# A change to a kernel

A Trainium2 kernel in raw Bass. Each change is traced through the code before it is run; then its result is given, and at the end why.

## The inputs

From the reference program:

~~~python
D_MODEL = 1024
BATCH = 1
SEQ = 256
DEPTH = 2
HEAD_DIM = 64
N_HEADS = D_MODEL // HEAD_DIM
D_FF = 4 * D_MODEL
DECAY_LORA = 64
AAA_LORA = 64
GATE_LORA = 160
N_SHIFT_MIX = 6
BLOCK_Q = 128
N_A_LAYERS = DEPTH // 2
N_B_LAYERS = DEPTH - N_A_LAYERS
NORM_EPS = 1e-6
GN_EPS = 64e-5
N_MIXERS = 2
NEG = -1e30
D_FF_2 = 4 * D_MODEL
RET_HEADS = 4
RET_DK = D_MODEL // RET_HEADS
RET_DV = 2 * RET_DK
RET_CHUNK = 128
RET_THETA = 10000.0
RET_IN = 2 * RET_HEADS * RET_DK + 2 * RET_HEADS * RET_DV
MOBA_HEADS = 8
MOBA_DH = D_MODEL // MOBA_HEADS
MOBA_BLOCK = 256
MOBA_TOPK = 3
MOBA_QCHUNK = 8
ROPE_THETA = 500000.0
ROPE_DIM = MOBA_DH // 4
MOBA_IN = 3 * MOBA_HEADS * MOBA_DH
_drawn_inputs = setup_inputs
def setup_inputs(seed=0):
    out = dict(first_inputs(seed))
    for name, value in second_inputs(seed + 1).items():
        if name != "x":
            out[name + "_2"] = value
    return out
def setup_inputs(seed=0):
    import zlib
    import numpy as np
    out = dict(_drawn_inputs(seed))
    spreads = {}
    factors = {'rwkv_w1': 8.0,
     'rwkv_w2': 8.0,
     'rwkv_a0': 2.977,
     'rwkv_a1': 3.052,
     'rwkv_a2': 3.171,
     'rwkv_k_k': 4.025,
     'rwkv_lnx_w': 2.787,
     'rwkv_lnx_b': 5.155,
     'kv_norm_g': 2.99,
     'k_norm_g': 5.84,
     'attn_norm_g': 5.918,
     'q_norm_g': 6.089,
     'ln_mlp_post_1_2': 2.787,
     'ln_mix_post_1_2': 2.904}
    for name, (base, spread) in spreads.items():
        noise = np.random.default_rng([zlib.crc32(name.encode()), seed]).standard_normal(out[name].shape)
        drawn = base * np.exp(spread * noise) if base else spread * noise
        out[name] = __import__('jax').numpy.asarray(drawn.astype(out[name].dtype))
    for name, factor in factors.items():
        out[name] = (out[name] * factor).astype(out[name].dtype)
    return out
~~~

## The kernel

This version passes the check below. Parts that the changes do not touch are left out, as marked.

~~~python
from contextlib import ExitStack
import numpy as np
import concourse.bass as bass
from concourse import mybir
F32 = mybir.dt.float32
F32R = mybir.dt.float32r
ACT = mybir.ActivationFunctionType
ALU = mybir.AluOpType
AXX = mybir.AxisListType.X
P = 128
D = 1024
T = 256
FF = 4096
MT = T // P
KT = D // P
RAW_RING, SPLIT_RING = 4, 2
UK, UN = 4, 512
# ... lines 18 to 34 left out
def plan():
    u0, chunk0, u, g = {}, {}, 0, 0
    readers = []
    for name, kt, nn in GEMMS:
# ... lines 39 to 43 left out
        u += nn * kt // UK
# ... lines 45 to 60 left out
TI = {t[0]: i for i, t in enumerate(TURNS)}
# ... lines 62 to 82 left out
def constants():
# ... lines 84 to 98 left out
    h = np.arange(D) // HD
# ... lines 100 to 123 left out
def build(nc, a, out):
    with ExitStack() as ctx:
        def sb(name, shape, dt=F32):
            return ctx.enter_context(nc.sbuf_tensor(name, shape, dt))
        def sem(name):
            return ctx.enter_context(nc.semaphore(name))
        X = sb("X", [P, MT, D])
        raw = sb("raw", [P, RAW_RING, UK, UN])
        whi = sb("whi", [P, SPLIT_RING, UK, UN], F32R)
        wlo = sb("wlo", [P, SPLIT_RING, UK, UN], F32R)
# ... lines 134 to 145 left out
        psum = [ctx.enter_context(nc.psum_tensor(f"bank{i}", [P, 512], F32)) for i in range(8)]
# ... lines 147 to 154 left out
        def gain(name, k):
            i = VECS.index(name)
# ... lines 157 to 159 left out
        norm_ss = small[:, 18:22].rearrange("p (m n) -> p m n", m=2)
        norm_ms, norm_rstd = small[:, 2:4], small[:, 4:6]
        norm_sd = small[:, 6:8]
        post_ss = small[:, 8:12].rearrange("p (m n) -> p m n", m=2)
        post_ms, post_sd, post_rstd = small[:, 12:14], small[:, 14:16], small[:, 16:18]
        eps_col = small[:, 22:23]
        norm_v, norm_w = small[:, 24:26], small[:, 26:28]
        bonus = small[:, 32:64]
        state_scale = small[:, 64:72]
# ... lines 169 to 174 stand in the diff
        XM = [at(6144, KT, T), at(4096, KT, T)]
        XA = at(14592, KT, T)
        w1s, a1s, g1s = at(8192, KT, LORA), at(8704, KT, LORA), at(9216, KT, GATE)
        w2s, a2s, g2a, g2b = at(10496, D), at(11520, D), at(12544, D), at(13568, D)
        QUARTER = GATE - P
        rT, kT, V, G = at(14592, KT, T), at(16640, KT, T), at(18688, MT, D), at(20736, MT, D)
        tw, ta, sga, sgb = at(22784, T), at(23040, T), at(23296, T), at(23552, T)
        k16 = kT.rearrange("p k (c t) -> p (k c) t", c=2)
# ... lines 183 to 189 left out
        Y = at(0, MT, D)
# ... lines 191 to 193 left out
        M2 = [at(14592, 4, 3, P), raw[:, 2].rearrange("p k n -> p (k n)")[:, UN:4 * UN].rearrange(
            "p (h b t) -> p h b t", h=4, b=3)]
        KB = at(9264, 4, P)
        W = at(9264, D)
# ... lines 198 to 202 left out
        BONUS = raw[:, 2].rearrange("p k (a t) -> p (k a) t", a=2)
        YQS = [raw[:, 2, 0], raw[:, 2, 0]] + [at(10496, UN)] * 2
        LNROW = raw[:, 3].rearrange("p (i k) n -> p i (k n)", i=2)
        ones, mids = at(24064, P), small[:, 104:120].unsqueeze(2)
        SPREAD = at(23040, KT, P)
        fK, fKP, fV, fQ = at(0, KT, T), at(8240, NH, T), at(12336, MT, D), at(14384, KT, T)
# ... lines 209 to 213 left out
        fO, fCAUSAL = at(22192, MT, D), at(7200, 384)
        rDEC, rCOS, rSIN = at(0, RET_H, T), at(1024, T), at(1280, T)
        rQ, rK = at(1536, RET_H, 2, T), at(7168, RET_H, 2, T)
        rV, rG = at(9216, MT, 2 * D), at(13312, MT, 2 * D)
        rA, rB = [at(17408 + 512 * i, 2, T) for i in range(2)], [at(18432 + 512 * i, 2, T) for i in range(2)]
        rPT = [at(o, 384) for o in (19456, 19840, 17408, 17792)]
        RET_BANK = [4, 6, 4, 6]
        POST = at(20224, 2, D)
        PTMP = at(22272, 2, MT, UN)
        mQ, mCOS, mSIN, mSWAP, mCAUSAL = at(0, KT, T), at(2048, T), at(2304, T), at(2560, ROPE), at(2592, 384)
        mTMP, mTMP2 = at(2976, 2, T), at(3488, 2, T)
        mK, mV = at(7168, KT, T), at(9216, MT, D)
        mRB = at(4000, T)
# ... lines 227 to 232 stand in the diff
        x_in = [sem(f"x_in{i}") for i in range(4)]
        ident_in, const_in, vecs_in, lora_in = sem("ident_in"), sem("const_in"), sem("vecs_in"), sem("lora_in")
        lnrow_in, fox_in, ret_in, moba_in = sem("lnrow_in"), sem("fox_in"), sem("ret_in"), sem("moba_in")
        post_in, out_done = sem("post_in"), sem("out_done")
        ss_done, ms_done, sd_done, rstd_done, xn_ready = (sem(n) for n in (
            "ss_done", "ms_done", "sd_done", "rstd_done", "xn_ready"))
        xn_act = sem("xn_act")
        turned, turned_hi, turned_lo, hT_ready = sem("turned"), sem("turned_hi"), sem("turned_lo"), sem("hT_ready")
        residual, eps_ready = sem("residual"), sem("eps_ready")
        row_ready, half_done = sem("row_ready"), sem("half_done")
        pss_done, pms_done, psd_done, ptmp_done = (sem(n) for n in (
            "pss_done", "pms_done", "psd_done", "ptmp_done"))
        up_done, up_low, up_sum, square_done, h_hi, h_lo = (sem(n) for n in (
            "up_done", "up_low", "up_sum", "square_done", "h_hi", "h_lo"))
        dve_step, pool_step = sem("dve_step"), sem("pool_step")
        first_mixed, first_hi, first_lo, mixed, mix_hi, mix_lo, lora1, lora1_act, lora2, lora2_read = (sem(n) for n in (
            "first_mixed", "first_hi", "first_lo", "mixed", "mix_hi", "mix_lo", "lora1", "lora1_act", "lora2", "lora2_read"))
        lw_ready, centred, exps_ready, sq_ready, sums_ready, sums_ms, sums_sd, rn_ready, rn_spread, spread_read = (
            sem(n) for n in ("lw_ready", "centred", "exps_ready", "sq_ready", "sums_ready", "sums_ms", "sums_sd",
                             "rn_ready", "rn_spread", "spread_read"))
        bonus_prod, bonus_sum, bonus_read, prepared, rho_ready, scale_ready = (sem(n) for n in (
            "bonus_prod", "bonus_sum", "bonus_read", "prepared", "rho_ready", "scale_ready"))
        pair_prod, pair_masked, half_prod, half_ready, inv_prod, inv_doubled, step_prod, doubled = (sem(n) for n in (
            "pair_prod", "pair_masked", "half_prod", "half_ready", "inv_prod", "inv_doubled", "step_prod", "doubled"))
        first_masked, level_masked, bonus_copied, bonus_turned = (sem(n) for n in (
            "first_masked", "level_masked", "bonus_copied", "bonus_turned"))
        beta_prod, beta_ready, turn_prod, ti_ready, tt_ready, corner_prod, corner_ready, p1_prod, p1_ready, \
            t12_prod, t12_ready, t22_ready = (sem(n) for n in (
                "beta_prod", "beta_ready", "turn_prod", "ti_ready", "tt_ready", "corner_prod",
                "corner_ready", "p1_prod", "p1_ready", "t12_prod", "t12_ready", "t22_ready"))
        rhs_prod, rhs_ready, sa_prod, sa_ready, y_prod, y_ready, keys_turned, keys_ready, state_prod, \
            state_ready = (sem(n) for n in (
                "rhs_prod", "rhs_ready", "sa_prod", "sa_ready", "y_prod", "y_ready",
                "keys_turned", "keys_ready", "state_prod", "state_ready"))
        kappa_ready, cleared = sem("kappa_ready"), sem("cleared")
        y_centred, y_squared, gn_ms, gn_sd, y_done, gate_ready = (sem(n) for n in (
            "y_centred", "y_squared", "gn_ms", "gn_sd", "y_done", "gate_ready"))
        wf_hi, wf_lo, f_prod, f_z, f_abs, f_ln, negc_ready, zeroed, bias_in = (sem(n) for n in (
            "wf_hi", "wf_lo", "f_prod", "f_z", "f_abs", "f_ln", "negc_ready", "zeroed", "bias_in"))
        logits, masked, maxed, expd, e_turned, pt_ready, av_prod, att_out = (sem(n) for n in (
            "logits", "masked", "maxed", "expd", "e_turned", "pt_ready", "av_prod", "att_out"))
        rope_swapped, rope_cos, roped = sem("rope_swapped"), sem("rope_cos"), sem("roped")
        rotated, scores, decayed, ret_prod, ret_ss, ret_ms, ret_sd, ret_out = (sem(n) for n in (
            "rotated", "scores", "decayed", "ret_prod", "ret_ss", "ret_ms", "ret_sd", "ret_out"))
        block = ctx.enter_context(nc.Block())
        def raw_full(u):
            return 16 * (u // RAW_RING + 1)
        @block.sync
        def _(sp):
            def load_unit(name, u, row):
                if u >= RAW_RING:
                    sp.wait_ge(lo_done, u - RAW_RING + 1)
                sp.dma_start(raw[:, u % RAW_RING].rearrange("p k n -> p (k n)"), a["w_" + name][row])\
                    .then_inc(raw_landed[u % RAW_RING], 16)
# ... lines 287 to 298 left out
            for n, dst in (("w2", w2s), ("a2", a2s)):
                for b in range(4):
                    cols, rows = slice(2 * b * P, 2 * (b + 1) * P), slice(b % 2 * LORA, (b % 2 + 1) * LORA)
                    sp.dma_start(dst[rows, cols], a[n][:, cols]).then_inc(lora_in, 16)
            sp.dma_start(g2a[:, :], a["g2a"]).then_inc(lora_in, 16)
            for b in range(4):
                cols = slice(b % 2 * UN, (b % 2 + 1) * UN)
# ... lines 306 to 308 left out
            for name, kt, nn in GEMMS:
                if kt:
                    for i in range(nn * kt // UK):
# ... lines 312 to 323 left out
                sp.wait_ge(residual, 28 + i + 1)
                sp.dma_start(out[0, m * P:(m + 1) * P, h * UN:(h + 1) * UN], X[:, m, h * UN:(h + 1) * UN])\
                    .then_inc(out_done, 16)
            sp.wait_ge(out_done, 64)
        @block.scalar
        def _(act):
            done = [0]
            def hi_unit(u):
                act.wait_ge(raw_landed[u % RAW_RING], raw_full(u))
# ... lines 333 to 338 stand in the diff
                    done[0] += 1
            def square(name, q):
                n, m, f = NORM0[TI[name]], q % 2, q // 2
                if RESIDUALS[name]:
                    act.wait_ge(residual, RESIDUALS[name])
                else:
                    act.wait_ge(x_in[q], 16)
                if q >= 2:
                    act.wait_ge(ss_done, 4 * n + q - 1)
                act.activation(JUNK[:, m], X[:, m, f * UN:(f + 1) * UN], ACT.Square,
                               accum_out=norm_ss[:, m, f:f + 1]).then_inc(ss_done, 1)
            def root(name):
                act.wait_ge(ms_done, ROOTS[name] + 1)
                act.activation(norm_sd, norm_v, ACT.Sqrt).then_inc(sd_done, 1)
            def norm_first():
# ... lines 354 to 357 left out
                for f in range(2):
                    s = slice(f * UN, (f + 1) * UN)
                    act.activation(XN[:, 1, s], X[:, 1, s], ACT.Copy, scale=norm_rstd[:, 1:2]).then_inc(xn_act, 1)
            def fetch(func, i=0):
                act.activation(small[:, i:i + 1], eps_col, func)
            def turn_hi(name, banks=None):
                i = TI[name]
                _, g, kt, _, half = TURNS[i]
                for b in banks or range(kt // 2):
# ... lines 367 to 370 left out
                    if g is None:
                        x = turn_slot(name, b)
                        act.activation(XH[:, x:x + 2], src, ACT.Copy).then_inc(turned_hi, 1)
                        continue
                    for j in range(2):
                        k = 2 * b + j
                        ins = act.activation(XH[:, half * KT + k], src[:, j], ACT.Copy, scale=gain(g, k))
                    ins.then_inc(turned_hi, 1)
            def read_chunk(name, n, put, ahead=False):
                g, kt = CHUNK0[name] + n, dict((q[0], q[1]) for q in GEMMS)[name]
                ue = U0[name] + (n + 1) * kt // UK
                hi_upto(ue + 1)
                act.wait_ge(unit_used, ue)
                if ahead:
                    hi_upto(ue + 2)
                for j in range(2):
                    put(n, j, psum[(g % 2) * 2 + j]).then_inc(acc_read["act"], 1)
            def by_feature(dst):
                return lambda n, j, b: act.activation(
                    dst[:, 4 * n + 2 * j:4 * n + 2 * j + 2], b[:, :].rearrange("p (a t) -> p a t", a=2), ACT.Copy)
            def squared_and_scaled(dst, g):
                def put(n, j, b):
                    k = 4 * n + 2 * j
                    ins = act.activation(fSQ[:, k:k + 2], b[:, :].rearrange("p (a t) -> p a t", a=2), ACT.Square)
                    if n == 1 and j == 1:
                        ins.then_inc(sq_ready, 1)
                    for e in range(2):
                        ins = act.activation(dst[:, k + e], b[:, e * T:(e + 1) * T], ACT.Copy, scale=gain(g, k + e))
                    return ins
                return put
            def by_token_plain(dst):
                return lambda n, j, b: act.activation(dst[:, j, n * UN:(n + 1) * UN], b[:, :], ACT.Copy)
            def by_token(dst, func=ACT.Copy):
                return lambda n, j, b: act.activation(dst[:, j, n * UN:(n + 1) * UN], b[:, :], func,
                                                      scale=norm_rstd[:, j:j + 1])
            def mlp(i, after):
                b, name, t0 = U0[f"mlp{i}"], f"mlp{i}", 4 * MLP_STEPS * i
                def low_half(t):
                    if t % 4 < 3:
                        act.wait_ge(up_done, (t0 + t) // 4 * 3 + t % 4 + 1)
                    else:
                        act.wait_ge(unit_used, b + (t - 3 if t > 3 else 2))
                    if t0 + t >= 4:
                        act.wait_ge(up_sum, t0 + t - 3)
                    act.activation(UPL[:, t % 4], psum[up_bank(t)][:, T:2 * T], ACT.Copy).then_inc(up_low, 1)
                def hidden_hi(t):
                    act.wait_ge(square_done, t0 + t + 1)
                    act.activation(XH[:, KT + t % 8], HID[:, t % 4], ACT.Copy).then_inc(h_hi, 1)
# ... lines 419 to 430 left out
                    hidden_hi(4 * j + 1)
                    hidden_hi(4 * j + 2)
                    hidden_hi(4 * j + 3)
                    if j:
                        hi_upto(ua + 6)
                hi_upto(b + MLP_UNITS)
                if after:
                    hi_upto(b + MLP_UNITS + 1)
# ... lines 439 to 459 stand in the diff
                act.wait_ge(sums_ms, i + 1)
                r = rn if i == 0 else frn
                act.activation(r, r, ACT.Sqrt).then_inc(sums_sd, 1)
            def attention(a0, heads, L, E, PT, name):
                for h in range(heads + 1):
                    if h < heads:
                        act.wait_ge(maxed, a0 + h + 1)
                        if h >= 2:
                            act.wait_ge(e_turned, a0 + h - 1)
                        for m in range(MT):
                            c0, c1 = (0, P) if m == 0 else (P, 3 * P)
                            ins = act.activation(E[:, h % 2, c0:c1], L[:, h % 2, c0:c1], ACT.Exp,
                                                 bias=att_nmax[:, h % 4, m:m + 1],
                                                 accum_out=att_sum[:, h % 16, m:m + 1])
                        ins.then_inc(expd, 1)
                    if h >= 1:
# ... lines 476 to 479 left out
                        act.activation(PT[:, g % 2], psum[2 + g % 2][:, 0:384], ACT.Copy).then_inc(pt_ready, 1)
# ... lines 481 to 483 left out
            def first_turned(b):
                act.wait_ge(turned, b + 1)
                for j in range(2):
                    k = 2 * b + j
                    ins = act.activation(hT[:, k], bank_kt(4 + b)[:, j], ACT.Copy, scale=gain("rwkv_norm_g", k))
                ins.then_inc(hT_ready, 1)
            def first_to_hi(b):
                act.wait_ge(first_mixed, b + 1)
                act.activation(XH[:, 2 * b:2 * b + 2], XM[0][:, 2 * b:2 * b + 2], ACT.Copy).then_inc(first_hi, 1)
# ... lines 493 to 500 left out
            def mix_to_hi(order, half):
                act.wait_ge(mixed, order)
                act.activation(XH[:, half * KT:(half + 1) * KT], XM[order % 2], ACT.Copy).then_inc(mix_hi, 1)
# ... lines 504 to 510 left out
            for q, (dst, func) in enumerate(((tw, ACT.Tanh), (ta, ACT.Copy))):
# ... lines 512 to 516 left out
            def low_rank_out(q, dst, bias):
                for b in range(4):
                    act.wait_ge(lora2, 4 * q + b + 1)
                    for j in range(2):
                        ins = act.activation(dst[:, 2 * b + j], bank_kt(4 + b)[:, j], ACT.Sigmoid,
                                             bias=gain(bias, 2 * b + j))
# ... lines 523 to 531 left out
            act.activation(lwT, sT, ACT.Copy, scale=-float(np.exp(-0.5))).then_inc(lw_ready, 1)
# ... lines 533 to 541 left out
            act.activation(E2, Lx, ACT.Exp, scale=-1.0).then_inc(exps_ready, 1)
# ... lines 543 to 546 left out
            for b in range(4):
                act.wait_ge(lora2, 8 + b + 1)
                act.activation(G[:, b // 2, (b % 2) * UN:(b % 2 + 1) * UN], psum[4 + b][:, :], ACT.Copy)\
# ... lines 550 to 553 left out
            def corner(c):
                for f in range(2):
                    act.wait_ge(first_masked, 2 * c + f + 1)
                    act.activation(MB[:, f], psum[4 + f][:, :].rearrange("p (h s) -> p h s", h=KT), ACT.Copy)\
                        .then_inc(beta_ready, 1)
                for f in range(2):
                    act.wait_ge(corner_prod, 2 * c + f + 1)
                    act.activation(X2[0:HD, f], psum[f][0:HD, :].rearrange("p (h s) -> p h s", h=KT), ACT.Copy)\
                        .then_inc(corner_ready, 1)
            corner(0)
            def norm_square(r):
                act.wait_ge(y_centred, r + 1)
                act.activation(YQS[r], Y[:, r // 2, (r % 2) * UN:(r % 2 + 1) * UN], ACT.Square).then_inc(y_squared, 1)
            def norm_root(r):
                act.wait_ge(gn_ms, r + 1)
                act.activation(gn_var, gn_var, ACT.Sqrt).then_inc(gn_sd, 1)
# ... lines 570 to 572 left out
            for c in range(2):
# ... lines 574 to 577 left out
                for i in range(5):
                    for f in range(2):
                        act.wait_ge(half_prod, 10 * c + 2 * i + f + 1)
                        act.activation(PM[c][:, f], psum[4 + f][:, :].rearrange("p (h s) -> p h s", h=KT), ACT.Copy)\
# ... lines 582 to 588 left out
                for f in range(2):
                    act.wait_ge(p1_prod, 2 * c + f + 1)
                    act.activation(X2[HD:P, f], psum[4 + f][HD:P, :].rearrange("p (h s) -> p h s", h=KT), ACT.Copy)\
                        .then_inc(p1_ready, 1)
                for f in range(2):
                    act.wait_ge(doubled, 10 * c + 8 + f + 1)
                    act.activation(PM[c][HD:P, f], TT_[HD:P, f], ACT.Copy).then_inc(t22_ready, 1)
                for f in range(2):
                    act.wait_ge(t12_prod, 2 * c + f + 1)
                    act.activation(PM[c][0:HD, f], psum[6 + f][0:HD, :].rearrange("p (h s) -> p h s", h=KT),
                                   ACT.Copy, scale=-1.0).then_inc(t12_ready, 1)
                if c == 0:
                    act.wait_ge(bonus_sum, 1)
                    act.activation(rn, psum[7][:, 0:T], ACT.Copy).then_inc(bonus_copied, 1)
                for g in range(4):
                    G_ = 4 * c + g
                    act.wait_ge(rhs_prod, G_ + 1)
                    act.activation(SR[g % 2], psum[4][:, 0:256], ACT.Copy, scale=-1.0).then_inc(rhs_ready, 1)
                    if c == 0 and g == 0:
                        act.wait_ge(bonus_turned, 1)
                        for q in range(2):
                            act.activation(
                                bonus[:, q * NH:(q + 1) * NH].rearrange("p (b j f) -> p j b f", b=2, j=4),
                                psum[7][:, T + q * P:T + (q + 1) * P].rearrange("p (j w) -> p j w", j=4)[:, :, 0:4]
                                .rearrange("p j (b f) -> p j b f", b=2), ACT.Copy).then_inc(bonus_read, 1)
                    if c == 0:
                        act.wait_ge(keys_turned, g + 1)
                        act.activation(KB, psum[6][:, :].rearrange("p (h s) -> p h s", h=4), ACT.Copy)\
# ... lines 617 to 620 left out
                    act.activation(SA[g % 2], psum[4][:, 256:512], ACT.Copy).then_inc(sa_ready, 1)
                    act.wait_ge(y_prod, G_ + 1)
                    act.activation(Y[:, c, g * 256:(g + 1) * 256], psum[5][:, 0:256], ACT.Copy).then_inc(y_ready, 1)
# ... lines 624 to 645 left out
            fetch(ACT.Sqrt)
# ... lines 647 to 649 left out
            act.activation(WFH, wf.rearrange("p k n -> p (k n)"), ACT.Copy).then_inc(wf_hi, 1)
# ... lines 651 to 658 left out
            act.activation(fl[0:NH, :], fl[0:NH, :], ACT.Exp, scale=-1.0).then_inc(f_abs, 1)
            act.wait_ge(f_abs, 2)
            act.activation(fl[0:NH, :], fl[0:NH, :], ACT.Ln, bias=1.0).then_inc(f_ln, 1)
# ... lines 662 to 673 left out
            fetch(ACT.Sqrt)
# ... lines 675 to 685 left out
            def head_sums_of_squares(h):
                for m in range(MT):
# ... lines 688 to 690 left out
                    act.activation(JUNK[:, m], psum[RET_BANK[h] + m][:, :], ACT.Square,
                                   accum_out=ret_sums[:, 2 * h + m:2 * h + m + 1]).then_inc(ret_ss, 1)
            def head_root(h):
                act.wait_ge(ret_ms, h + 1)
                act.activation(ret_sums[:, 2 * h:2 * h + 2], ret_sums[:, 2 * h:2 * h + 2], ACT.Sqrt).then_inc(ret_sd, 1)
# ... lines 696 to 701 left out
            fetch(ACT.Sqrt)
# ... lines 703 to 706 left out
            fetch(ACT.Sqrt, 28)
# ... lines 708 to 717 left out
            fetch(ACT.Sqrt, 30)
# ... lines 719 to 745 left out
            fetch(ACT.Sqrt)
# ... lines 747 to 754 left out
        def _(dve):
            done = [0]
            steps = [0]
            def step(ins):
                steps[0] += 1
                ins.then_inc(dve_step, 1)
                dve.wait_ge(dve_step, steps[0])
            def lo_unit(u):
# ... lines 763 to 768 stand in the diff
                    done[0] += 1
            def stats(name):
                n = NORM0[TI[name]]
                dve.wait_ge(ss_done, 4 * (n + 1))
                step(dve.tensor_tensor(norm_ms, norm_ss[:, :, 0], norm_ss[:, :, 1], ALU.add))
                last = dve.tensor_scalar(norm_v, norm_ms, 1.0 / D, NORM_EPS, ALU.mult, ALU.add)
                if name in ROOTS:
                    last.then_inc(ms_done, 1)
# ... lines 777 to 779 left out
                if name in ("mlp0", "mlp1"):
                    last = dve.reciprocal(norm_w, norm_v)
                elif name in ("mlp2", "mlp3"):
                    last = dve.scalar_tensor_tensor(norm_w, norm_v, NORM_EPS, norm_v, ALU.mult, ALU.mult)
                else:
                    if name == "kv":
                        dve.tensor_scalar(norm_w, norm_v, HD * NORM_EPS, None, ALU.mult)
# ... lines 787 to 790 left out
            def norm_first():
                stats("rwkv")
                for f in range(2):
                    s = slice(f * UN, (f + 1) * UN)
                    dve.tensor_scalar(XN[:, 0, s], X[:, 0, s], norm_rstd[:, 0:1], None, ALU.mult).then_inc(xn_ready, 1)
            def turn_lo(name, banks=None):
                i = TI[name]
                _, g, kt, _, half = TURNS[i]
                for b in banks or range(kt // 2):
# ... lines 800 to 802 left out
                    if g is None:
                        dve.tensor_tensor(XL[:, k:k + 2], src, XH[:, k:k + 2].bitcast(F32), ALU.subtract)\
                            .then_inc(turned_lo, 1)
                        continue
                    for j in range(2):
                        ins = dve.scalar_tensor_tensor(XL[:, k + j], src[:, j], gain(g, 2 * b + j),
                                                       XH[:, k + j].bitcast(F32), ALU.mult, ALU.subtract)
                    ins.then_inc(turned_lo, 1)
            def residual_chunks(name, after):
                for n in range(2):
                    g = CHUNK0[name] + n
                    ue = U0[name] + 3 + n
                    lo_upto(ue + 1)
                    if n:
                        turn_lo(after, (0, 1))
                    dve.wait_ge(unit_used, ue)
# ... lines 819 to 821 left out
            def mlp(i, after):
# ... lines 823 to 830 left out
                def hidden_lo(t):
                    dve.wait_ge(h_hi, t0 + t + 1)
                    dve.tensor_tensor(XL[:, KT + t % 8], HID[:, t % 4], XH[:, KT + t % 8].bitcast(F32), ALU.subtract)\
                        .then_inc(h_lo, 1)
                lo_upto(b + 2)
                for j in range(MLP_STEPS):
# ... lines 837 to 843 left out
                    for f in range(UK):
# ... lines 845 to 850 left out
                if after:
                    for n in range(2):
                        if n:
                            lo_upto(b + MLP_UNITS + 1)
                            turn_lo(after, (0, 1))
                        dve.wait_ge(unit_used, b + MLP_UNITS - 1 + n)
                        for m in range(MT):
                            x = X[:, m, n * UN:(n + 1) * UN]
                            dve.scalar_tensor_tensor(x, psum[2 + 2 * n + m][:, :], norm_w[:, m:m + 1], x,
                                                     ALU.mult, ALU.add).then_inc(residual, 1)
                    lo_upto(b + MLP_UNITS + 2)
                    turn_lo(after, (2, 3))
# ... lines 863 to 888 stand in the diff
                dve.tensor_scalar(r, psum[bank][:, 0:T], scale, eps, ALU.mult, ALU.add).then_inc(sums_ms, 1)
            def head_inverses(i):
                r = rn if i == 0 else frn
                dve.wait_ge(sums_sd, i + 1)
                if i == 0:
                    step(dve.tensor_scalar(r, r, 1e-12, None, ALU.max))
                dve.reciprocal(r, r).then_inc(rn_ready, 1)
            def head_sums(i, scale, eps):
                head_means(i, scale, eps)
# ... lines 898 to 911 left out
            def attention(a0, heads, scale, L, CAUSAL, dh, O, name):
                per = 512 // (MT * dh)
                for h in range(heads + 4):
                    if h < heads:
# ... lines 916 to 918 left out
                        dve.scalar_tensor_tensor(L[:, h % 2], psum[h % 2][:, 0:384], scale, CAUSAL,
# ... lines 920 to 933 left out
            dve.memset(eps_col, NORM_EPS).then_inc(eps_ready, 1)
            norm_first()
            def mix_tiles(order, mu, ks):
                dst = XA if order == 3 else XM[order % 2]
# ... lines 938 to 941 left out
            def mix(order, mu):
                mix_tiles(order, mu, range(KT)).then_inc(mixed, 1)
            def mix_to_lo(j, order, half):
                dve.wait_ge(mix_hi, j)
                s = slice(half * KT, (half + 1) * KT)
                dve.tensor_tensor(XL[:, s], XM[order % 2], XH[:, s].bitcast(F32), ALU.subtract).then_inc(mix_lo, 1)
            def first_to_lo(b):
                dve.wait_ge(first_hi, b + 1)
                s = slice(2 * b, 2 * b + 2)
                dve.tensor_tensor(XL[:, s], XM[0][:, s], XH[:, s].bitcast(F32), ALU.subtract).then_inc(first_lo, 1)
            for b in range(4):
                s = slice(2 * b, 2 * b + 2)
                dve.wait_ge(hT_ready, b + 1)
                dve.tensor_tensor(xxT[:, s, 1:T], hT[:, s, 0:T - 1], hT[:, s, 1:T], ALU.subtract)
# ... lines 956 to 998 left out
            step(dve.tensor_tensor(state_scale, Lc[:, :, 0, P], mid2[:, :, 0], ALU.subtract))
            step(dve.tensor_tensor(state_scale, state_scale, mid2[:, :, 1], ALU.add))
            dve.tensor_tensor(Lx, Lx, mids.broadcast_to((P, 2 * KT, LW)), ALU.subtract).then_inc(centred, 1)
# ... lines 1002 to 1014 left out
            for p in range(KT):
                ins = dve.tensor_scalar(sqT[:, p], aT[:, p], 1.0, gain("k_a", p), ALU.subtract, ALU.mult)
# ... lines 1017 to 1041 left out
            def level(c, i, work):
                for f in range(2):
                    n = 10 * c + 2 * i + f
                    rows = slice(0, P if i < 4 else HD)
                    dve.wait_ge(inv_prod, n + 1)
                    dve.tensor_tensor(TI_[rows, f], TI_[rows, f], bank8(6 + f)[rows], ALU.subtract).then_inc(inv_doubled, 1)
# ... lines 1048 to 1050 left out
                    else:
                        dve.wait_ge(step_prod, 2 * c + f + 1)
                        dve.tensor_tensor(TT_[:, f], TT_[:, f], bank8(f), ALU.subtract).then_inc(doubled, 1)
                work(i)
            def pair_mask(c, g):
# ... lines 1056 to 1060 left out
                for h in range(4):
                    dve.wait_ge(pair_prod, 4 * G_ + h + 1)
                    b = psum[h][:, 0:3 * P].rearrange("p (b t) -> p b t", b=3)
                    for rows, ts in ((slice(0, HD), slice(0, HD)), (slice(0, P), slice(HD, P))):
# ... lines 1065 to 1072 left out
            def group_norm(r, part):
# ... lines 1074 to 1079 left out
                elif part == 1:
                    dve.tensor_tensor(y, y, gn_mean.unsqueeze(2).broadcast_to((P, 8, HD)), ALU.subtract)\
                        .then_inc(y_centred, 1)
                elif part == 2:
# ... lines 1084 to 1086 left out
                elif part == 3:
# ... lines 1088 to 1090 left out
                elif part == 4:
# ... lines 1092 to 1097 left out
            def first_work(i):
                for q in {0: (0,), 4: (1,)}.get(i, ()):
                    dve.wait_ge(acc_read["act"], READ_COUNT[CHUNK0["r"] + q][1])
                    s = slice(q * KT, (q + 1) * KT)
                    dve.tensor_tensor(AR[:, s, 1], r16[:, s], E1[:, s, 1:LW], ALU.mult).then_inc(rho_ready, 1)
                if i == 4:
                    dve.wait_ge(rho_ready, 2)
                    dve.wait_ge(kappa_ready, 1)
                    dve.wait_ge(lo_done, U0["rwo"])
# ... lines 1107 to 1118 left out
            for c in range(2):
# ... lines 1120 to 1123 left out
                for g in range(4):
# ... lines 1125 to 1132 left out
                    elif c and g == 0:
# ... lines 1134 to 1136 left out
                    elif g == 2:
                        for part in range(3, 6):
                            group_norm(1, part)
                    elif g == 3:
# ... lines 1141 to 1160 left out
            dve.tensor_tensor(WFL, wf.rearrange("p k n -> p (k n)"), WFH.bitcast(F32), ALU.subtract).then_inc(wf_lo, 1)
# ... lines 1162 to 1165 left out
            def normed_keys(b):
                dve.wait_ge(rn_spread, 4 + b + 1)
                for f in range(2):
                    s = slice(f * HD, (f + 1) * HD)
                    ins = dve.tensor_tensor(fKP[s, 2 * b + f:NH:8], bank_kt(4 + b)[s], fK[s, b:KT:4], ALU.mult)
                ins.then_inc(spread_read, 1)
            def normed_queries(b):
                dve.wait_ge(rn_spread, 8 + b + 1)
                for f in (1, 0):
                    s = slice(f * HD, (f + 1) * HD)
# ... lines 1176 to 1198 left out
            step(dve.scalar_tensor_tensor(fz[0:NH, :], fz[0:NH, :], 0.0, fl[0:NH, :], ALU.min, ALU.subtract))
# ... lines 1200 to 1220 left out
            for i, (name, dst) in enumerate((("rq", rQ), ("rk", rK))):
                for n in range(2):
                    g = CHUNK0[name] + n
                    ue = U0[name] + 2 * (n + 1)
                    lo_upto(ue + 1)
                    dve.wait_ge(unit_used, ue)
                    for j in range(2):
# ... lines 1228 to 1233 left out
                        dve.tensor_tensor(dst[:, h, 0], rA[s][:, 0], rB[s][:, 1], ALU.subtract)
                        dve.tensor_tensor(dst[:, h, 1], rB[s][:, 0], rA[s][:, 1], ALU.add).then_inc(rotated, 1)
                        if j == 0:
                            lo_upto(ue + 2)
# ... lines 1238 to 1296 left out
            def read_scaled(name, dst, n):
                g, ue = CHUNK0[name] + n, U0[name] + 2 * (n + 1)
                lo_upto(ue + 1)
                dve.wait_ge(unit_used, ue)
# ... lines 1301 to 1304 left out
            def rope(i, name, src, b):
                s = slice(2 * b, 2 * b + 2)
# ... lines 1307 to 1315 left out
            for i, (name, src, after) in enumerate((("mq", mQ, "mk"), ("mk", mK, "mv"))):
# ... lines 1317 to 1333 left out
        def _(pool):
# ... lines 1335 to 1350 left out
            def gate(r):
                c, cols, n = r // 2, slice((r % 2) * UN, (r % 2 + 1) * UN), 3 * r
# ... lines 1353 to 1373 left out
            pool.wait_ge(lo_done, U0["rwo"])
# ... lines 1375 to 1411 left out
        def _(pe):
# ... lines 1413 to 1455 left out
            def chunk(name, n, form, half=0, kts=KT, ready=None, by_rows=False, mids=()):
# ... lines 1457 to 1460 left out
                for kg in range(kts // UK):
                    u = U0[name] + n * (kts // UK) + kg
                    for first_kt, work in mids:
                        if first_kt == kg * UK:
                            work()
                    pe.wait_ge(lo_done, u + 1)
                    s = u % SPLIT_RING
                    for k in range(UK):
                        kt = kg * UK + k
# ... lines 1470 to 1474 left out
                        if by_rows and kg == kts // UK - 1:
# ... lines 1476 to 1478 left out
                        if form == "token":
                            for m in range(MT):
                                ins = passes(psum[(g % 2) * 2 + m][:, :], (XH, XL), (whi, wlo),
                                             (slice(None), x, slice(m * P, (m + 1) * P)),
                                             (slice(None), s, k), first, last)
                        else:
                            for f in range(UK):
                                o = psum[(g % 2) * 2 + f // 2][:, (f % 2) * T:(f % 2 + 1) * T]
                                ins = passes(o, (whi, wlo), (XH, XL),
                                             (slice(None), s, k, slice(f * P, (f + 1) * P)),
                                             (slice(None), x), first and f % 2 == 0, last and f % 2 == 1)
                    if by_rows and kg == kts // UK - 1:
                        for m in range(MT):
                            for k in range(UK):
                                x = (half * KT + kg * UK + k) % (2 * KT)
                                ins = passes(psum[(g % 2) * 2 + m][:, :], (XH, XL), (whi, wlo),
                                             (slice(None), x, slice(m * P, (m + 1) * P)),
                                             (slice(None), s, k), False, k == UK - 1)
                            if m == 0:
                                ins.then_inc(half_done, 1)
                    ins.then_inc(unit_used, 1)
# ... lines 1500 to 1505 left out
            def mlp(i, after):
                b, name, t0 = U0[f"mlp{i}"], f"mlp{i}", 4 * MLP_STEPS * i
                def up(u, j, kg):
                    pe.wait_ge(lo_done, u + 1)
                    for f in range(UK):
# ... lines 1511 to 1516 left out
                        for k2 in range(0, UK, 2):
                            kt = kg * UK + k2
                            if t == 0:
                                pe.wait_ge(turned_lo, SPLIT0[TI[name]] + kt // 2 + 1)
                            cols = slice(f * P, (f + 1) * P)
                            for e in range(2):
                                pe.matmul(bank[:, :], whi[:, u % SPLIT_RING, k2 + e, cols],
                                          XHL[:, kt + e].rearrange("p h t -> p (h t)"), start=(kt + e == 0), stop=False)
                            for e in range(2):
                                ins = pe.matmul(bank[:, 0:T], wlo[:, u % SPLIT_RING, k2 + e, cols], XH[:, kt + e],
                                                start=False, stop=(kt + e == KT - 1))
                        if kg and f < UK - 1:
                            ins.then_inc(up_done, 1)
                    ins.then_inc(unit_used, 1)
                def down(u, n, j):
                    pe.wait_ge(lo_done, u + 1)
# ... lines 1533 to 1536 left out
                    for q in range(UK * MT):
                        k, m = (q % UK, q // UK) if by_rows else (q // MT, q % MT)
                        if end and n == 1 and after and q == UK:
# ... lines 1540 to 1543 left out
                        if by_rows and q == UK - 1:
                            ins.then_inc(half_done, 1)
                    ins.then_inc(unit_used, 1)
# ... lines 1547 to 1716 left out
            def r_tiles():
                g = CHUNK0["r"] + 1
                pe.wait_ge(acc_read["act"], READ_COUNT[g - 2][1])
                for kt in range(KT):
                    u, k = U0["r"] + 2 + kt // UK, kt % UK
                    pe.wait_ge(lo_done, u + 1)
# ... lines 1723 to 1727 left out
                    if k == UK - 1:
                        ins.then_inc(unit_used, 1)
# ... lines 1730 to 1883 left out
            def both_columns(name, ready, ahead, after=None):
                for kg in range(2):
                    for n in range(2):
# ... lines 1887 to 1889 left out
                        pe.wait_ge(lo_done, u + 1)
                        by_rows = after is None and kg == 1 and n == 1
                        for q in range(UK * MT):
# ... lines 1893 to 1903 left out
                            if by_rows and q == UK - 1:
                                ins.then_inc(half_done, 1)
                        ins.then_inc(unit_used, 1)
# ... lines 1907 to 2078 left out
~~~

## The check

Each version is built for the chip and then run in the instruction-level simulator with its race detector on. The run must end, and the outputs must be finite and agree with the reference within bounds. A version can fail by a data race, a semaphore race, a deadlock, NaN or inf, wrong values, a read of memory that it has not written, or a refusal by the build. The simulator fills memory that was never written with NaN and refuses most reads of bytes that still belong to an earlier tile.

## Change 1, to the kernel above

~~~diff
--- before.py
+++ after.py
@@ -169,6 +169,8 @@
         gn_mean, gn_var = small[:, 72:80], small[:, 88:96]
         XN, JUNK = at(4096, MT, D), at(6144, 2, UN)
         UPL, UPZ, HID = at(8240, 4, T), at(9264, 2, T), at(9776, 4, T)
+        def squares_order(i):
+            return ((0, 0), (0, 1), (1, 0), (1, 1)) if i in (0, 3) else ((0, 0), (1, 0), (0, 1), (1, 1))
         def up_bank(t):
             return (0, 1, 2, 3)[t] if t < 4 else (0, 1, 6, 7)[t % 4]
         hT, xxT = at(0, KT, T), at(2048, KT, T)
@@ -227,6 +229,7 @@
         mL, mE, mPT = at(11264, 2, 384), at(12032, 2, 384), at(12800, 2, 384)
         mO = at(13568, MT, D)
         raw_landed = [sem(f"raw_landed{i}") for i in range(RAW_RING)]
+        hi_half = sem("hi_half")
         hi_done, lo_done, unit_used = sem("hi_done"), sem("lo_done"), sem("unit_used")
         acc_read = {"act": sem("acc_read_act"), "dve": sem("acc_read_dve")}
         spread_in = sem("spread_in")
@@ -333,6 +336,15 @@
                 if u >= SPLIT_RING:
                     act.wait_ge(unit_used, u - SPLIT_RING + 1)
                 act.activation(whi[:, u % SPLIT_RING], raw[:, u % RAW_RING], ACT.Copy).then_inc(hi_done, 1)
+            def hi_halves(u):
+                act.wait_ge(raw_landed[u % RAW_RING], raw_full(u))
+                if u >= SPLIT_RING:
+                    act.wait_ge(unit_used, u - SPLIT_RING + 1)
+                for e in range(2):
+                    s = slice(e * UK // 2, (e + 1) * UK // 2)
+                    act.activation(whi[:, u % SPLIT_RING, s], raw[:, u % RAW_RING, s], ACT.Copy)\
+                        .then_inc(hi_done if e else hi_half, 1)
+                done[0] += 1
             def hi_upto(n):
                 while done[0] < min(n, UNITS):
                     hi_unit(done[0])
@@ -439,21 +451,24 @@
                     turn_hi(after, (0, 1))
                     hi_upto(b + MLP_UNITS + 2)
             def post_norm(i, u_of, bank0):
-                for n in range(2):
-                    hi_upto(u_of(n) + 1)
-                    for m in range(MT):
-                        if n == 0 or m:
-                            act.wait_ge(unit_used, u_of(n))
-                        else:
-                            act.wait_ge(half_done, i + 1)
-                        if n:
-                            act.wait_ge(pss_done, 4 * i + m + 1)
-                        act.activation(JUNK[:, m], psum[bank0 + 2 * n + m][:, :], ACT.Square,
-                                       accum_out=post_ss[:, m, n:n + 1]).then_inc(pss_done, 1)
-                        if n:
-                            act.wait_ge(pms_done, 2 * i + m + 1)
-                            act.activation(post_sd[:, m:m + 1], post_ms[:, m:m + 1], ACT.Sqrt, scale=1.0 / D,
-                                           bias=norm_w[:, m:m + 1] if i % 2 else eps_col).then_inc(psd_done, 1)
+                order = squares_order(i)
+                hi_upto(u_of(0) + 1)
+                for q, (n, m) in enumerate(order):
+                    if (q == 2 if i == 0 else q == 0) and i < 3:
+                        hi_upto(u_of(1))
+                        hi_halves(u_of(1))
+                    if m == 0 and n:
+                        act.wait_ge(half_done, i + 1)
+                    else:
+                        act.wait_ge(unit_used, u_of(n))
+                    if n:
+                        act.wait_ge(pss_done, 4 * i + order.index((0, m)) + 1)
+                    act.activation(JUNK[:, m], psum[bank0 + 2 * n + m][:, :], ACT.Square,
+                                   accum_out=post_ss[:, m, n:n + 1]).then_inc(pss_done, 1)
+                    if n:
+                        act.wait_ge(pms_done, 2 * i + m + 1)
+                        act.activation(post_sd[:, m:m + 1], post_ms[:, m:m + 1], ACT.Sqrt, scale=1.0 / D,
+                                       bias=norm_w[:, m:m + 1] if i % 2 else eps_col).then_inc(psd_done, 1)
             def head_squares(i, src):
                 act.activation(KKSQ if i == 0 else fSQ, src, ACT.Square).then_inc(sq_ready, 1)
             def head_roots(i):
@@ -763,6 +778,14 @@
                 dve.wait_ge(hi_done, u + 1)
                 dve.tensor_tensor(wlo[:, u % SPLIT_RING], raw[:, u % RAW_RING],
                                   whi[:, u % SPLIT_RING].bitcast(F32), ALU.subtract).then_inc(lo_done, 1)
+            def lo_halves(i, u):
+                for e in range(2):
+                    s = slice(e * UK // 2, (e + 1) * UK // 2)
+                    dve.wait_ge(hi_done if e else hi_half, u + 1 if e else i)
+                    ins = dve.tensor_tensor(wlo[:, u % SPLIT_RING, s], raw[:, u % RAW_RING, s],
+                                            whi[:, u % SPLIT_RING, s].bitcast(F32), ALU.subtract)
+                ins.then_inc(lo_done, 1)
+                done[0] += 1
             def lo_upto(n):
                 while done[0] < min(n, UNITS):
                     lo_unit(done[0])
@@ -863,26 +886,36 @@
             def post_norm(i, ue, bank0, row):
                 if i % 2 == 0:
                     dve.wait_ge(post_in, 16 * (i + 2))
+                order = squares_order(i)
                 def gained(n, m):
-                    dve.wait_ge(pss_done, 4 * i + 2 * n + m + 1)
+                    if n == 0:
+                        dve.wait_ge(unit_used, ue - (4 if i == 0 else 1))
+                    elif m == 0:
+                        dve.wait_ge(half_done, i + 1)
+                    else:
+                        dve.wait_ge(unit_used, ue)
                     dve.tensor_tensor(PTMP[:, n, m], psum[bank0 + 2 * n + m][:, :], POST[:, row, n * UN:(n + 1) * UN],
                                       ALU.mult).then_inc(ptmp_done, 1)
                 lo_upto(ue)
                 gained(0, 0)
-                gained(0, 1)
-                lo_upto(ue + 1)
+                if i in (0, 3):
+                    gained(0, 1)
+                if i < 3:
+                    lo_halves(i + 1, ue)
                 for m in range(MT):
-                    dve.wait_ge(pss_done, 4 * i + 3 + m)
+                    gained(1, m)
+                    dve.wait_ge(pss_done, 4 * i + order.index((1, m)) + 1)
                     dve.tensor_tensor(post_ms[:, m:m + 1], post_ss[:, m, 0:1], post_ss[:, m, 1:2], ALU.add)\
                         .then_inc(pms_done, 1)
-                    gained(1, m)
                     dve.wait_ge(psd_done, 2 * i + m + 1)
                     step(dve.reciprocal(post_rstd[:, m:m + 1], post_sd[:, m:m + 1]))
-                    dve.wait_ge(ptmp_done, 4 * i + 3 + m)
+                    dve.wait_ge(ptmp_done, 4 * i + (3 + m if i in (0, 3) else 2 + 2 * m))
                     for n in range(2):
                         x = X[:, m, n * UN:(n + 1) * UN]
                         dve.scalar_tensor_tensor(x, PTMP[:, n, m], post_rstd[:, m:m + 1], x, ALU.mult, ALU.add)\
                             .then_inc(residual, 1)
+                    if m == 0 and i in (1, 2):
+                        gained(0, 1)
             def head_means(i, scale, eps):
                 r, bank = (rn, 2) if i == 0 else (frn, 4)
                 dve.wait_ge(sums_ready, i + 1)
~~~

### Trace

1. The diff in order.
- `squares_order(i)`: the order of the four (n, m) reads, column first for i in (0, 3), row first for i in (1, 2).
- `hi_half`: a new semaphore.
- `hi_halves(u)`: ScalarE writes `whi` slot u % 2 in two halves from `raw` slot u % 4, incrementing `hi_half`, then `hi_done`.
- ScalarE `post_norm`: new order of Square reads of `psum[bank0 + 2n + m]`, with `half_done`, `unit_used`, `pss_done`, `pms_done`, `psd_done`.
- `lo_halves(i, u)`: VectorE writes `wlo` in two halves; one `lo_done`.
- VectorE `post_norm`: `gained` no longer waits on `pss_done`; it waits on `unit_used` or `half_done`. `PTMP`, `ptmp_done` and `residual` remain.

2. Slices of the halves. With `UK = 4`, e=0 gives 0:2 and e=1 gives 2:4. Both halves of `whi` and `wlo` are covered, with the F32R outputs and F32 bitcasts of the whole-unit form. Shapes agree on [128, 2, 512]. This closes.

3. Can `hi_half` be met early or never? Calls happen for i = 0, 1, 2, so it reaches 1, 2, 3; VectorE waits `hi_half >= i` with arguments 1, 2, 3. Only ScalarE increments it, once per call. The second half waits `hi_done >= u + 1`, the value the whole unit would have given. Units 0..u-1 gave u increments if `done[0] == u` at the call; `hi_upto(u_of(1))` raises it to at least u. Whether an omitted caller has already gone further is in left-out lines, so no finding rests there.

4. Slot reuse. `hi_halves` waits `unit_used >= u - 1`, so unit u-2, the last user of the slot, has been read. VectorE writes `wlo` only after `hi_half`, which follows that wait. `raw` refill waits `lo_done`, raised by the second half; the Trainium skill gives VectorE a strict FIFO queue, and the first half precedes it there. PE waits `lo_done >= u + 1`; VectorE reached this through both halves' waits. Closed.

5. `pss_done` arithmetic. For i=0 the order is (0,0),(0,1),(1,0),(1,1): VectorE waits 4i+3 and 4i+4. For i=1 the order is (0,0),(1,0),(0,1),(1,1): (1,0) is index 1, giving 4i+2; (1,1) is index 3, giving 4i+4. At 4i+2 both columns of row 0 are summed; at 4i+4 both of row 1. `JUNK[:, m]` reuse waits `order.index((0, m)) + 1`: 1 and 3 for i=1, both already issued. Correct.

6. `ptmp_done` arithmetic. For i=0 and 3, `gained` runs (0,0),(0,1),(1,0),(1,1), with waits 3 and 4. For i=1, 2 it runs (0,0),(1,0), then after row 0 (0,1), then (1,1), with waits 2 and 4. Each wait covers the two tiles its row uses. `residual` still rises twice per row, rows in order.

7. Could the engines deadlock? For i=0 ScalarE takes (0,0) and (0,1), then `hi_upto(u_of(1))` and the halves, then (1,0). VectorE's `lo_upto(ue)` needs the whole units ScalarE reaches before its third Square; the halves come next, then `gained(1, 0)` on `half_done`. Neither engine needs the other's later work. For i=1 ScalarE does the halves first, waiting `unit_used >= ue - 1` once the raw unit has landed, taking `u_of(1)` as `ue`. PE needs `lo_done` up to ue for its last unit, which VectorE provides before `gained`. For i=3 no halves exist on either side. The waits form no cycle in the printed lines.

8. Are the PE results complete when `gained` reads? For n=0 the wait is `unit_used >= ue - 4` (i=0) or `ue - 1`. A column of four units in the first case, or the last unit of column 0 otherwise, ends there if `u_of(0)` matches; its definition at the call is left out. For n=1, m=0, `half_done >= i + 1` follows the by-rows m=0 matmuls: `if by_rows and q == UK - 1`. For m=1 `unit_used >= ue`. Reads after PE writes are ordered.

9. What did the removed wait carry besides? Before, `dve.wait_ge(pss_done, 4 * i + 2 * n + m + 1)` put VectorE's read of a bank after ScalarE's Square of the same bank. Is it replaced? Take i=0, (0,0). ScalarE: `act.wait_ge(unit_used, u_of(n))`, then Square over `psum[bank0][:, :]`. VectorE: `dve.wait_ge(unit_used, ue - 4)`, then `tensor_tensor` over `psum[bank0 + 2 * n + m][:, :]`, the same bank, all 128 partitions, 512 columns. Both are released by the same PE increment, and nothing printed orders the two.

10. The same for (1,0) at i=1: ScalarE waits `half_done >= 2`, then `pss_done`; VectorE waits `half_done >= 2`. Both read `psum[bank0 + 2]`. For (1,1) both wait on `unit_used` at the end of the last unit; the Square of `bank0 + 3` and `gained(1, 1)` are again unordered. The sites recur for all four i.

11. Does it matter that both are reads? The Trainium skill's PSUM page says two engines on one bank and quadrant at once raise `PSUM_COLLISION`, reads against reads included, ScalarE with VectorE measured, with colliding readers getting wrong data. So the removed wait was the bank guard. Disjointness is no help: the ranges are identical.

12. Bank reuse by later PE writes. The final `residual` of a call follows `psd_done` of row 1, hence all four Squares, and VectorE's own reads. Whether PE reuses a bank after row 0 alone is in left-out lines and is not judged.

13. Weighing. The semaphore counts, halves and slot reuse close. What remains is the pair of whole-bank reads by ScalarE and VectorE, released by one event, with no order between them. It is present at every call. If the detector reports read-read bank conflicts, the first report should be a PSUM bank conflict at the i=0 call; if it looks only at pairs with a write, the version should pass. The forecast is a bank conflict, with real doubt about that detector.

Verdict before the run: it fails with a data race (chance of passing: 45 in 100).

### Result

The version failed with a data race.

~~~text
PsumBankConflict: PSUM bank conflict (core 0): Activation READ(bank2) and the earlier DVE READ(bank2) both use PSUM bank 2, partitions 0-31, and nothing orders them: the earlier instruction is DVE instruction #849 and engine Activation is only synchronized with DVE instructions through #844.
Prior Instruction I-4142 : DVE TensorTensor wait:S[half_done]>=1 out=[dt.float32@arena_set+23296:[[24320, 128], [1, 512]]] in=[dt.float32@bank2_set:[[512, 128], [1, 512]], dt.float32@arena_set+20736:[[24320, 128], [1, 512]]] op=AluOpType.mult  update:S[ptmp_done]++1
Current Instruction I-1842 : ACT Activation wait:S[pss_done]>=1 out=[dt.float32@arena_set+6144:[[24320, 128], [1, 512]], dt.float32@small_set+9:[[128, 128], [1, 1]]] in=[dt.float32@bank2_set:[[512, 128], [1, 512]], 0, 1, 0] func=ActivationFunctionType.Square  update:S[pss_done]++1
~~~

## Trying a fix

Steps 9 to 11 name the fault. At i=0, `gained(1, 0)` on `half_done>=1` is DVE #849; ScalarE's Square on `pss_done>=1` knows DVE only through #844, so both read bank 2 unordered. Every `gained` needs its own Square's `pss_done` count in the new order.

~~~diff
--- before.py
+++ after.py
@@ -889,10 +889,5 @@
                 order = squares_order(i)
                 def gained(n, m):
-                    if n == 0:
-                        dve.wait_ge(unit_used, ue - (4 if i == 0 else 1))
-                    elif m == 0:
-                        dve.wait_ge(half_done, i + 1)
-                    else:
-                        dve.wait_ge(unit_used, ue)
+                    dve.wait_ge(pss_done, 4 * i + order.index((n, m)) + 1)
                     dve.tensor_tensor(PTMP[:, n, m], psum[bank0 + 2 * n + m][:, :], POST[:, row, n * UN:(n + 1) * UN],
                                       ALU.mult).then_inc(ptmp_done, 1)
~~~

Each product now follows the Square of its own bank, and through it the PE writes. For i=1 the four counts are 4i+1, 4i+2, 4i+3 and 4i+4 in call order. ScalarE raises each before its `pms_done` wait, so no cycle appears. The halves and row order stay. The remaining risk is a second fault in left-out lines, such as PE reusing a row 1 bank after row 0's `residual`. Chance of passing: 85 in 100.

The patched version passed the check.

The pass confirms that the `pss_done` counts order each pair of reads and close no cycle; the patched version was not run on a chip. The patch cures the fault and keeps the halves and the row order. It gives up `gained` running before or beside its own Square. "Every `gained` needs" goes too far: at `i` = 0 the two n = 0 tiles are likely ordered already, through `hi_done`.

## Why change 1 failed

The rule stands in the Trainium skill's PSUM page: two engines on one bank and quadrant at once collide, reads included, with mostly wrong data and error 1004. Before the change, `dve.wait_ge(pss_done, 4 * i + 2 * n + m + 1)` put each VectorE read behind ScalarE's Square of the same bank. A chip would be harmed when the two reads overlap in time (not run).

The trace in hindsight. Steps 10 and 11 decided it, with step 9's question of what the removed wait carried. Step 9 is likely false for its example: "nothing printed orders the two" at `i` = 0, tile (0, 0). If `u_of(1)` equals `ue`, `u_of(0)` equals `ue - 4` and no left-out caller has gone further, `hi_upto(u_of(0) + 1)` stops at `ue - 3`. ScalarE then brings `hi_done` to `ue` only after Squares (0, 0) and (0, 1), and `lo_upto(ue)` waits for that. The pair reported is (1, 0) of `i` = 0, the kind step 10 described for `i` = 1. The doubt in step 13 about read against read is settled: the checker reports it. Steps 3, 8 and 12 left omitted lines unjudged, and the patched version passed with them as they are.

To carry over. When a wait between two readers of one PSUM bank is replaced by each reader's wait on the producer, check whether anything still orders the readers. The Trainium skill's PSUM page counts two engines' simultaneous reads of one bank and quadrant as a collision.
